# A change to a kernel

A Trainium2 kernel in raw Bass. Each change is traced through the code before it is run; then its result is given, and at the end why.

## The inputs

From the reference program:

~~~python
D_MODEL = 1024
BATCH = 1
SEQ = 512
DEPTH = 1
HEAD_DIM = 64
N_HEADS_NSA = 8
N_KV_NSA = 2
GROUP_NSA = N_HEADS_NSA // N_KV_NSA
N_HEADS_FOX = 8
MIX_WIDTH = (N_HEADS_NSA + N_HEADS_FOX) * HEAD_DIM
NSA_Q_W = N_HEADS_NSA * HEAD_DIM
NSA_KV_W = N_KV_NSA * HEAD_DIM
FOX_W = N_HEADS_FOX * HEAD_DIM
PROJ_SIZES = (NSA_Q_W, NSA_KV_W, NSA_KV_W, NSA_KV_W, NSA_KV_W, NSA_KV_W, NSA_KV_W,
              3 * N_HEADS_NSA, FOX_W, FOX_W, FOX_W, N_HEADS_FOX)
IN_WIDTH = sum(PROJ_SIZES)
D_FF = 2816
D_PLE = 256
ROPE_THETA = 500000.0
ROT_DIM = HEAD_DIM // 4
CMP_BLOCK = 32
CMP_STRIDE = 16
CMP_HIDDEN = 256
SEL_BLOCK = 64
SEL_TOPK = 16
WINDOW = 512
NSA_Q_BLOCK = 32
FOX_Q_BLOCK = 128
FORCED_SCORE = 1e6
EPS = 1e-6
NEG = -1e30
N_META = 16
HGRN_HEADS = 8
HGRN_EXPAND = 128
HGRN_FDIM = HGRN_HEADS * HGRN_EXPAND
HGRN_VDIM = D_MODEL
HGRN_HEAD_V = HGRN_VDIM // HGRN_HEADS
CONV_DIM = D_MODEL
CONV_WIDTH = 3
FFN_CONV_WIDTH = 3
CHUNK = 64
IN_TOTAL = sum(IN_SIZES)
def setup_inputs(seed=0):
    out = dict(first_inputs(seed))
    for name, value in second_inputs(seed + 1).items():
        if name != "x":
            out[name + "_2"] = value
    return out
def setup_inputs(seed=0):
    import zlib
    import numpy as np
    out = dict(_drawn_inputs(seed))
    spreads = {}
    factors = {'q_norm_nsa': 2.757,
     'k_norm_cmp': 3.819,
     'k_norm_slc': 5.796,
     'k_norm_win': 6.628,
     'cmp_pos_k': 8.0,
     'cmp_pos_v': 3.469,
     'ffn2_norm': 3.491,
     'ple_gate_norm': 6.872,
     'ple_norm': 2.844,
     'lb_param_2': 8.0,
     'attn_norm_w_2': 4.246,
     'hgrn_norm_w_2': 61.747,
     'ffn_norm_w_2': 26.692,
     'ffn_conv_b_2': 40.075,
     'final_norm_w_2': 7.79}
    for name, (base, spread) in spreads.items():
        noise = np.random.default_rng([zlib.crc32(name.encode()), seed]).standard_normal(out[name].shape)
        drawn = base * np.exp(spread * noise) if base else spread * noise
        out[name] = jnp.asarray(drawn.astype(out[name].dtype))
    for name, factor in factors.items():
        out[name] = (out[name] * factor).astype(out[name].dtype)
    return out
~~~

## The kernel

This version passes the check below. Parts that the changes do not touch are left out, as marked.

~~~python
from contextlib import ExitStack
import concourse.bass as bass
from concourse import mybir
F32 = mybir.dt.float32
F32R = mybir.dt.float32r
BF16 = mybir.dt.bfloat16
U8 = mybir.dt.uint8
ACT = mybir.ActivationFunctionType
ALU = mybir.AluOpType
AX_X = mybir.AxisListType.X
P = 128
D = 1024
KD = D // P
S = 512
M = 16
# ... lines 16 to 21 left out
NKV = 2
DP = 256
CB, CS = 32, 16
NC = (S - CB) // CS + 1
CH = 256
# ... lines 27 to 32 left out
VH = 8
HG = VH // 2
# ... lines 35 to 68 left out
        at = 0
# ... lines 70 to 86 left out
NSA_KEYS = [(b, t, g) for g in range(NKV) for b, t in enumerate((U_KS, U_KW))]
# ... lines 88 to 98 left out
def level_sequence():
    seq, b = [], 0
    for lv in range(-1, LEVELS):
        for n in range(VH):
# ... lines 103 to 109 left out
def level_updates():
    n, out = 0, {}
    for lv in range(-1, LEVELS):
        if lv >= 0:
            n += meta_updates(lv - 1)
            out[lv - 1, META] = n
        for g in range(2):
            n += 1
            out[lv, g] = n
# ... lines 119 to 125 stand in the diff
LEVEL_SEQ = level_sequence()
LEVEL_UP = level_updates()
FIRST_CP = 5
LEVEL_CP0 = sum(lv < FIRST_CP for lv, _, _ in LEVEL_SEQ)
P2 = 5
N_ROWS = sum(len(r) for r in ROWS[1:]) + 2 * len(HEAD_ROWS)
N_CONST = 7
SLAB = 212800
def build(nc, a, out):
    ctx = ExitStack()
    with ctx:
        place = {"end": 0}
        def area(nbytes):
            at = place["end"]
            place["end"] = at + (nbytes + 31) // 32 * 32
            return at
        base = (nc.sbuf_base + 31) // 32 * 32
        ctx.enter_context(nc.sbuf_tensor("slab", [P, SLAB // 4], F32))
        def at(name, shape, off, dt=F32):
            return nc.alloc_sbuf_tensor_at(name, shape, dt, offset=base + off)
        def sb(name, shape, dt=F32):
            n = 1 if dt == U8 else 2 if dt == BF16 else 4
            for x in shape[1:]:
                n *= x
            return at(name, shape, area(n), dt)
        h = sb("h", [P, KD, T])
        XN = area(2 * KD * T * 4)
        xh = at("xh", [P, KD, T], XN, F32R)
        xl = at("xl", [P, KD, T], XN + KD * T * 4, F32R)
        raw = sb("raw", [P, 2, UNIT])
        whi = sb("whi", [P, 2, UNIT], F32R)
        WLO = area(2 * UNIT * 4)
        wlo = at("wlo", [P, 2, UNIT], WLO, F32R)
        TMP = area(4 * T * 4)
        tmp = at("tmp", [P, 4, T], TMP)
        ident = sb("ident", [P, P])
        ident_b = sb("ident_b", [P, P], BF16)
        causal = sb("causal", [P, P], BF16)
        headones = sb("headones", [P, P])
        rot = sb("rot", [P, P])
        COS = area(2 * S * 4)
        cosb = at("cosb", [P, S], COS)
        sinb = at("sinb", [P, S], COS + S * 4)
        cmpneg = sb("cmpneg", [P, TT, 32], BF16)
        cmprow = sb("cmprow", [P, TT])
        levelmask = sb("levelmask", [P, 8, P], U8)
        cols = sb("cols", [P, 3, P])
        ones1 = sb("ones1", [P, 1])
        epsc = sb("epsc", [P, 1])
        warm = sb("warm", [P, 4])
        negones = sb("negones", [FL0 + NH, P])
        headsel = sb("headsel", [FL0 + NH, NH])
        forget_b = sb("forget_b", [FL0 + NH, 1])
        rbs = sb("rbs", [P, T])
        std = sb("std", [P, 112])
        rstd = sb("rstd", [P, 112])
        lb = sb("lb", [P, 2, 8])
        lbt = sb("lbt", [P, 4, 8])
        ttm = sb("ttm", [P, 2, VH, 8])
        AR = area(2 * FT * S * 4)
        act_h = at("act_h", [P, FT, S], AR, F32R)
        act_l = at("act_l", [P, FT, S], AR + FT * S * 4, F32R)
        x_tok = at("x_tok", [P, TT, D], AR)
        meta_tok = at("meta_tok", [M, D], AR + 16384)
        rows_t = at("rows_t", [P, 3, P], AR + 20480)
        levels_f = at("levels_f", [P, 8, P], AR + 22528)
        causal_f = at("causal_f", [P, P], AR + 26624)
        cmpneg_f = at("cmpneg_f", [P, TT, 32], AR + 27136)
# ... lines 194 to 205 stand in the diff
        kcr = at("kcr", [P, 64], R2 + 42496)
        vcmp = at("vcmp", [P, NKV, TT, HD], AR + U_KS * S * 4)
        cstat = sb("cstat", [P, 4, 2 * TT])
        gsig = at("gsig", [P, TT, 24], R2 + 43264)
        w2 = at("w2", [P, 2, 2, HD], R2 + 43776)
        stat = at("stat", [P, 4, 12], R2 + 44800)
        otok = at("otok", [P, TT, D], XN + 4096)
        qs = at("qs", [P, 2, S], AR + U_KC * S * 4, F32R)
        FOX_SLOT = (W_OUT1 + 1) % 2
        kfox = whi[:, FOX_SLOT, :].rearrange("p (e x s) -> p e x s", e=2, x=2)
# ... lines 216 to 218 left out
        cum = at("cum", [NH, S], R2 + 38912)
        osq = at("osq", [P, S], XN + 28672)
        kch = at("kch", [P, 2, 64], R2 + 40960, F32R)
        flg = [at("flg_ln", [NH, S], R2 + 30720), at("flg_log", [NH, S], R2 + 36864), at("flg_in", [NH, S], R2 + 28672)]
        gateT1 = at("gateT1", [FL0 + NH, S], R2 + 40960)
# ... lines 224 to 230 left out
        gateT = at("gateT", [P, KD, S], AR)
        eT = at("eT", [P, KD, T], XN + KD * T * 4)
        p_tok = at("p_tok", [P, TT, DP], COS)
        p_h = at("p_h", [P, 2, S], COS, F32R)
        p_l = at("p_l", [P, 2, S], XN, F32R)
        Q = at("Q", [P, VH, T], AR)
        Fg = at("Fg", [P, VH, T], AR + 16896)
        V = at("V", [P, TT + 1, D], AR + 33792)
        GA = at("GA", [P, KD, T], AR + 54272)
        YB = at("YB", [P, KD, T], AR + 71168)
        K = at("K", [P, VH, T], XN)
        Ad = at("Ad", [P, VH, S], XN + 16896)
        Am = sb("Am", [M, VH, M])
        Amx = at("Amx", [M, 2, S], COS)
        vmeta = at("vmeta", [M, 2, UC], COS)
        x_meta = at("x_meta", [P, KD, 48], COS + T * 4, F32R)
        Tev = at("Tev", [P, 4224], AR + 16896)
        Tod = at("Tod", [P, 4 * T], TMP)
        decays = at("decays", [P, UNIT], WLO + W_OUT2 % 2 * UNIT * 4)
        hgain = at("hgain", [P, KD, S], XN)
        y_tok = at("y_tok", [P, TT, D], AR + 4096)
        assert place["end"] <= SLAB, place["end"]
        ps = ctx.enter_context(nc.psum_tensor("ps", [P, 8, 512], F32))
        def sem(name):
            return ctx.enter_context(nc.semaphore(name))
# ... lines 256 to 313 left out
        k_hi = sem("k_hi")
        k_lo = sem("k_lo")
        q_hi = sem("q_hi")
        q_lo = sem("q_lo")
        fox_k_hi = sem("fox_k_hi")
        fox_k_lo = sem("fox_k_lo")
        fox_q_hi = sem("fox_q_hi")
        fox_q_lo = sem("fox_q_lo")
        vtr = sem("vtr")
        vf_ready = sem("vf_ready")
# ... lines 324 to 329 stand in the diff
        cmp_sq = sem("cmp_sq")
        cmp_step = sem("cmp_step")
        g_ready = sem("g_ready")
        gate_mm = sem("gate_mm")
        fl_step = sem("fl_step")
        fl_v = sem("fl_v")
        c_staged = sem("c_staged")
        score_done = sem("score_done")
        nmax_done = sem("nmax_done")
        cmax_done = sem("cmax_done")
# ... lines 340 to 398 left out
        def w_view(buf, slot, kt):
            return buf[:, slot, :].rearrange("p (k n) -> p k n", k=kt)
# ... lines 401 to 407 left out
        def made_decays(lv):
            n = S >> lv
            c = VH * (S // 2 - 2 * n)
            flat = Tod[:, 0:VH * n] if lv == 1 else decays[:, c:c + VH * n]
            return flat.rearrange("p (n b) -> p n b", n=VH)
# ... lines 413 to 435 left out
        def _(sp):
            def const(dst, src):
                sp.dma_start(dst, src).then_inc(const_in, 16)
            sp.dma_start(ident[:], a["k_ident"]).then_inc(ident_in, 16)
# ... lines 440 to 455 left out
                for half in range(2):
                    sp.dma_start(rows_t[r:r + 1, 2, half * HD:(half + 1) * HD], a[name]).then_inc(rows_in, 16)
                r += 1
            for dst, src in ((levels_f, "k_levels"), (causal_f, "k_causal"), (cmpneg_f, "k_cmpneg")):
                sp.dma_start(dst[:], a[src]).then_inc(masks_in, 16)
            def constants_in():
                const(headones[:], a["k_headones"])
                const(rot[:], a["k_rot"])
                const(cosb[:], a["k_cos"])
                const(sinb[:], a["k_sin"])
                const(cmprow[:], a["k_cmprow"])
                const(headsel[:], a["k_headsel"])
                const(forget_b[FL0:FL0 + NH, :], a["b_forget"].rearrange("a n -> n a"))
            def load(u, slot, kt, src):
                sp.wait_ge(lo_ready, u - 1)
                sp.dma_start(w_view(raw, slot, kt), src).then_inc(raw_in[slot], 16)
            def col_unit(name):
                w = a[name][0].rearrange("(k p) n -> p k n", p=P)
                return lambda c: w[:, :, bass.ds(c, UC)]
            def up(first, wa, wb):
                wa, wb = col_unit(wa), col_unit(wb) if isinstance(wb, str) else wb
                s = first % 2
                if first == 0:
                    load(2, s, KD, wa(UC))
# ... lines 480 to 501 left out
            def cmp_weights(n, half):
                w1_in = a[("cmp_k_w1", "cmp_v_w1")[n]][0].rearrange("(k p) n -> p k n", p=P)
                sp.dma_start(w1[:, n, 8 * half:8 * half + 8], w1_in[:, 8 * half:8 * half + 8]).then_inc(cmp_in[n], 16)
# ... lines 505 to 549 left out
        def _(pool):
# ... lines 551 to 553 left out
            def lo(u, slot, n=UNIT):
                pool.wait_ge(hi_ready, u + 1)
                for c in range(0, n, LO_PIECE):
                    d = slice(c, c + LO_PIECE)
# ... lines 558 to 566 left out
            for c in range(UNIT // LO_PIECE):
                d = slice(c * LO_PIECE, (c + 1) * LO_PIECE)
# ... lines 569 to 576 left out
            for dst, src in ((levelmask, levels_f), (causal, causal_f), (cmpneg, cmpneg_f), (ident_b, ident)):
# ... lines 578 to 588 left out
            def q_lo_of(n, q, u, ready, done):
                e = n % 2
                d, other = slice(e * HD, (e + 1) * HD), slice((1 - e) * HD, (2 - e) * HD)
# ... lines 592 to 636 left out
        def _(act):
            def hi(u, slot, landed, used=None, n=UNIT):
# ... lines 639 to 641 left out
                nc.scalar.activation(whi[:, slot, 0:n], raw[:, slot, 0:n], ACT.Copy).then_inc(hi_ready, 1)
# ... lines 643 to 656 left out
            def rounded(w, n, dst, gain, c0):
                act.wait_ge(h_ready, KD * w + n + 1)
                nc.scalar.activation(dst[:, n, c0:T], h[:, n, c0:T], ACT.Copy, scale=col(gain, n)).then_inc(xh_ready, 1)
# ... lines 660 to 662 left out
            def ffn_up(g, first, conv=False, ahead=0, last=True):
                def step(i, ahead):
# ... lines 665 to 673 left out
                    for j in range(2):
                        act.wait_ge(prod_done, FT * g + 2 * i + j + 1)
                        nc.scalar.activation(act_h[:, bass.ds(2 * i + j, 1), :],
                                             tmp[:, 2 + j:3 + j, 0:S], ACT.Copy).then_inc(acth_done, 1)
# ... lines 678 to 708 left out
            nc.scalar.activation(cols[:, 0, 0:KD], ps[:, 1, 0:KD], ACT.Copy).then_inc(cols_ready, 1)
            act.wait_ge(cols_ready, 1)
            def hi_first_two():
                act.wait_ge(raw_in[1], 16)
                nc.scalar.activation(whi[:, 1, :], raw[:, 1, :], ACT.Copy).then_inc(hi_ready, 2)
            def first_hi():
                act.wait_ge(raw_in[0], 16)
                for c in range(UNIT // LO_PIECE):
                    d = slice(c * LO_PIECE, (c + 1) * LO_PIECE)
                    piece = nc.scalar.activation(whi[:, 0, d], raw[:, 0, d], ACT.Copy)
                    piece.then_inc(hi_piece, 1)
            for n in range(KD):
                act.wait_ge(h_ready, n + 1)
                nc.scalar.activation(xh[:, n, M:T], ps[:, X_BANK[n], :], ACT.Copy, scale=col("ffn1_norm", n)).then_inc(xh_ready, 1)
# ... lines 723 to 733 left out
            for t in range(3):
                r = KD if t == 0 else 0
                nc.scalar.activation(cols[:, t, r:NROWS[t]], ps[:, 4, t * P + r:t * P + NROWS[t]], ACT.Copy).then_inc(cols_ready, 1)
            nc.scalar.activation(h[:, :, 0:M], ps[:, 4, 384:384 + KD * M].rearrange("p (n m) -> p n m", n=KD), ACT.Copy).then_inc(meta_ready, 1)
# ... lines 738 to 753 left out
                nc.scalar.activation(tmp[:, 0, 0:S], uT[:, t, :], ACT.Square).then_inc(usq, 1)
            def head_std(n):
                act.wait_ge(ussq, n + 1)
                if n:
                    act.wait_ge(unorm, n)
                nc.scalar.activation(tmp[:, 1, 0:S], ps[:, SUM_BANK, :], ACT.Sqrt, bias=epsc[:, 0:1], scale=1.0 / HD).then_inc(ustd, 1)
            def windows(t, kind):
                for par in range(2):
                    for g in range(NKV):
# ... lines 763 to 768 stand in the diff
                        if of == g:
                            nc.scalar.activation(ksel[e * HD:(e + 1) * HD, g, b, 0, :], uT[g * HD:(g + 1) * HD, t, :], ACT.Copy).then_inc(k_hi, 1)
            def values(n):
                act.wait_ge(vtr, n + 1)
                nc.scalar.activation(vtok[:, :, n * P:(n + 1) * P], ps[:, turn_bank(n), :].rearrange("p (i d) -> p i d", i=TT),
                                     ACT.Copy).then_inc(v_ready, 1)
            def fox_values(b):
                act.wait_ge(tiles_done, tile0(W_IN1) + 12 + 8 + b + 1)
                for i in range(2 * (b % 2), 2 * (b % 2) + 2):
                    nc.scalar.activation(vtok[:, i, 2 * P + b // 2 * UC:2 * P + (b // 2 + 1) * UC], ps[:, b, i % 2 * UC:(i % 2 + 1) * UC],
                                         ACT.Copy, scale=rstd[:, 1 + i:2 + i]).then_inc(vf_ready, 1)
            def stage_q(n):
                d = slice(n % 2 * HD, (n % 2 + 1) * HD)
                nc.scalar.activation(qs[d, n % 2, :], uT[d, U_QA + n // 2, :], ACT.Copy).then_inc(q_hi, 1)
            def stage_fox_q(n):
                d = slice(n % 2 * HD, (n % 2 + 1) * HD)
                nc.scalar.activation(qfox[d, n % 2, :], uT[d, U_QF + n // 2, :], ACT.Copy).then_inc(fox_q_hi, 1)
# ... lines 786 to 794 left out
            head_std(2)
            head_square_of(3)
            hi_one(GATE_UNIT, KD * P)
            head_std(3)
            head_square_of(4)
            head_std(4)
            head_square_of(5)
            act.wait_ge(rope_step, 3)
            windows(U_KC, 0)
            hi_one(W_IN1 + 6)
# ... lines 805 to 810 stand in the diff
            head_std(7)
            head_square_of(8)
# ... lines 813 to 820 stand in the diff
            for c in range(3):
                nc.scalar.activation(gsig[:, :, GATE_OF[c]:24:3], ps[:, SMALL_BANK, 0:TT * 24].rearrange("p (i n) -> p i n", i=TT)[:, :, c:24:3],
                                     ACT.Sigmoid).then_inc(g_ready, 1)
            act.wait_ge(fl_v, 2)
            nc.scalar.activation(flg[1][:], flg[0][:], ACT.Exp).then_inc(fl_step, 1)
# ... lines 826 to 831 stand in the diff
                    nc.scalar.activation(hid[:, 1 - n, mt, :, 0:NC], ps[:, SMALL_BANK, c0:c0 + NKV * NC].rearrange("p (g n) -> p g n", g=NKV),
                                         ACT.Silu).then_inc(hid_ready, 1)
            hi_one(W_IN1 + 10)
            head_square_of(10)
            keys_hi(1)
            head_std(10)
            head_square_of(11)
            act.wait_ge(cmp_mm, 2)
            nc.scalar.activation(kcsq[:], ps[:, SMALL_BANK, HID0:HID0 + 64], ACT.Square).then_inc(cmp_sq, 1)
            hi_one(W_IN1 + 11)
# ... lines 842 to 844 left out
            nc.scalar.activation(kcr[:], ps[:, SMALL_BANK, HID0 + 192:HID0 + 256], ACT.Sqrt, bias=epsc[:, 0:1], scale=1.0 / HD).then_inc(cmp_sq, 1)
# ... lines 846 to 855 left out
            nc.scalar.activation(kch[:, 0, :], kcmp[:], ACT.Copy).then_inc(k_hi, 1)
            act.wait_ge(vcmp_zero, 1)
            for i in range(TT):
                r = slice(32 * i, 32 * i + 32)
                nc.scalar.activation(vcmp[r, :, i, :], ps[r, SMALL_BANK, HID0 + 64:HID0 + 192].rearrange("p (g d) -> p g d", g=NKV),
                                     ACT.Copy).then_inc(vcmp_ready, 1)
# ... lines 862 to 881 left out
            for s in range(NS + LAG_T):
# ... lines 883 to 907 left out
                if s >= LAG_T:
# ... lines 909 to 913 left out
                    nc.scalar.activation(probT[:, q % 3, 0:i + 1, :],
                                         ps[:, 3 + q % 3, 0:(i + 1) * P].rearrange("p (k q) -> p k q", k=i + 1),
                                         ACT.Copy).then_inc(ptev_done, 1)
# ... lines 917 to 921 left out
            for n in range(KD):
                act.wait_ge(otr, n + 1)
                gain = col("out_norm_nsa", n) if n < 4 else col("out_norm_fox", n - 4)
                nc.scalar.activation(mixh[:, n, M:T], ps[:, 4 + n % 4, :], ACT.Copy, scale=gain).then_inc(xh_ready, 1)
# ... lines 926 to 933 left out
            for e in range(2):
                nc.scalar.activation(p_h[:, e, :], ps[:, 4 + e, :], ACT.Copy).then_inc(ph_ready, 1)
            ffn_up(1, W_UP2, ahead=1, last=False)
            for n in range(KD):
                act.wait_ge(tiles_done, tile0(W_PLP) + n + 1)
                nc.scalar.activation(eT[:, n, M:T], ps[:, E_BANK[n], :], ACT.Copy).then_inc(e_ready, 1)
# ... lines 940 to 971 left out
            nc.scalar.activation(x_meta[:, :, 0:32], xh[:, :, 0:32].bitcast(F32), ACT.Copy).then_inc(xm_made, 1)
            nc.scalar.activation(x_meta[:, :, 32:48], xl[:, :, 0:M].bitcast(F32), ACT.Copy).then_inc(xm_made, 1)
# ... lines 974 to 988 left out
            def meta_rest(u):
# ... lines 990 to 992 left out
                nc.scalar.activation(vmeta[:, u % 2, :], ps[32:32 + M, 3 * (u % 2), 0:UC], ACT.Copy).then_inc(vm_copied, 1)
# ... lines 994 to 1000 left out
            for g in range(VH // 2):
                heads = slice(2 * g, 2 * g + 2)
                nc.scalar.activation(K[:, heads, :], Fg[:, heads, :], ACT.Copy, scale=-1.0, bias=1.0).then_inc(k_made, 1)
            hi_one(W_IN2 + 37)
            for idx, (lv, n, bank) in enumerate(LEVEL_SEQ):
                if FIRST_CP <= lv < 7:
                    act.wait_ge(lev_mm, idx + 1)
                    w = 1 << lv
                    for r in range(0, P, 2 * w):
                        last = nc.scalar.activation(Ad[r:r + w, n, :].rearrange("p (i t) -> p i t", i=TT)[:, :, r + w:r + 2 * w],
                                                    ps[r:r + w, bank, :].rearrange("p (i t) -> p i t", i=TT)[:, :, r + w:r + 2 * w], ACT.Copy)
                    last.then_inc(lev_cp, 1)
                if lv >= 7:
# ... lines 1014 to 1016 left out
                    nc.scalar.activation(dst, ps[:, bank, 0:w], ACT.Copy).then_inc(lev_cp, 1)
# ... lines 1018 to 1025 left out
            def out_rounded(n):
                act.wait_ge(normed, n + 1)
                nc.scalar.activation(out2h[:, n, :], GA[:, n, :], ACT.Copy).then_inc(xh_ready, 1)
            for n in range(VH + 3):
                if n < VH:
# ... lines 1031 to 1033 left out
                    nc.scalar.activation(Amx[:, n % 2, :], ps[0:M, 2 + n % 2, :], ACT.Copy).then_inc(amx_cp, 1)
# ... lines 1035 to 1040 left out
                if n in range(1, VH + 1):
# ... lines 1042 to 1052 left out
            for n in range(KD):
# ... lines 1054 to 1056 left out
                nc.scalar.activation(hgain[:, n, :], h[:, n, M:T], ACT.Copy, scale=col("final_norm_w_2", n)).then_inc(hg_ready, 1)
# ... lines 1058 to 1061 left out
            for i in range(TT):
                act.wait_ge(fT, i + 1)
                nc.scalar.activation(y_tok[:, i, 0:S], ps[:, i, :], ACT.Copy, scale=rstd[:, 1 + i:2 + i]).then_inc(f_ready[0], 1)
        @block.vector
        def _(dve):
# ... lines 1067 to 1201 left out
            def positions(n, kind):
                dve.wait_ge(blk_cp, 4 * (n + 1))
                t, r = column("cmp_pos_v" if kind else "cmp_pos_k")
                pos = cols[:, t, r:r + 16].unsqueeze(2).to_broadcast([P, 16, NC])
                for g in range(NKV):
                    nc.vector.tensor_tensor(blk[:, kind, :, g, 0:NC], blk[:, kind, :, g, 0:NC], pos, ALU.add).then_inc(blk_ready, 1)
            for n in range(5):
                take(n)
            dve.wait_ge(const_in, 16 * N_CONST)
# ... lines 1211 to 1223 left out
            head_norm(4)
            take(9)
            rope(2)
            head_norm(5)
            dve.wait_ge(tiles_done, used_count(GATE_UNIT))
            nc.vector.tensor_tensor(gateT1[:], ps[0:FL0 + NH, 2, :], rbs[0:FL0 + NH, M:T], ALU.mult).then_inc(u_ready, 1)
            positions(1, 0)
            rope(3)
            take_fox(0)
# ... lines 1233 to 1239 stand in the diff
            take_fox(2)
            dve.wait_ge(gate_mm, 1)
            dve.wait_ge(fl_v, 1)
            nc.vector.memset(hid[:], 0.0).then_inc(hid_zero, 1)
            nc.vector.scalar_tensor_tensor(flg[0][:], flg[2][:], -1.0, flg[2][:], ALU.mult, ALU.min).then_inc(fl_v, 1)
            rope(6)
            head_norm(7)
            take_fox(3)
            head_norm(8)
            take_fox(4)
            head_norm(9)
            take_fox(5)
# ... lines 1252 to 1257 stand in the diff
            for i in range(TT):
                gc = gsig[:, i, :].rearrange("p (n c) -> p n c", c=3)[:, :, GATE_OF[0]]
                nc.vector.tensor_scalar(gc, gc, cmprow[:, i:i + 1], None, ALU.mult).then_inc(gc_ready, 1)
            take_fox(6)
            head_norm(10)
            take_fox(7)
            head_norm(11)
            dve.wait_ge(vtr, 1)
            dve.wait_ge(fl_v, 4)
# ... lines 1267 to 1275 left out
            nc.vector.scalar_tensor_tensor(kcmp[:], ps[:, SMALL_BANK, HID0:HID0 + 64], col("k_norm_cmp"), kcr[:], ALU.mult, ALU.mult).then_inc(cmp_step, 1)
# ... lines 1277 to 1356 left out
            for half in range(2):
                for i in range(TT):
                    nc.vector.tensor_scalar(diag[:, half, i, :], ident[:], rstd[:, 2 * i + half:2 * i + half + 1], None,
# ... lines 1360 to 1486 left out
            for u in range(4):
                dve.wait_ge(tiles_done, used_count(W_IN2 + 32 + u))
                dve.wait_ge(vm_copied, u + 1)
                f = slice(u * UC, (u + 1) * UC)
# ... lines 1491 to 1512 left out
            nc.vector.memset(Am[:], 0.0).then_inc(am_zero, 1)
            dve.wait_ge(am_zero, 1)
            idx = 0
            def select(lv, last):
                nonlocal idx
                while True:
# ... lines 1519 to 1521 left out
                    if lv < 7 and n == META:
                        nc.vector.copy_predicated(Am[:], levelmask[0:M, lv + 1, 0:M].unsqueeze(1).to_broadcast([M, VH, M]),
                                                  ps[0:M, bank, 0:VH * M].rearrange("p (n m) -> p n m", n=VH)).then_inc(lev_sel, 1)
# ... lines 1525 to 1535 left out
            def meta_update(lv):
# ... lines 1537 to 1539 left out
                elif H < M:
                    mb = M // (2 * H)
                    mt = pairs(Fg, 0, M, 1)[:, :, :, :, 0] if lv == 0 else \
                        ttm[:, lv % 2, :, 0:2 * mb].rearrange("p n (b e) -> p n b e", e=2)
                    mk = pairs(K, 0, M, H)[:, :, :, 0, :]
                    link(nc.vector.tensor_tensor(mk, mk, mt[:, :, :, 1].unsqueeze(3).to_broadcast([P, VH, mb, H]), ALU.mult))
                    if 2 * H < M:
                        mq = pairs(Q, 0, M, H)[:, :, :, 1, :]
                        link(nc.vector.tensor_tensor(mq, mq, mt[:, :, :, 0].unsqueeze(3).to_broadcast([P, VH, mb, H]), ALU.mult))
                        link(nc.vector.tensor_tensor(ttm[:, (lv + 1) % 2, :, 0:mb], mt[:, :, :, 0], mt[:, :, :, 1], ALU.mult))
                assert up_n[0] == LEVEL_UP[lv, META]
            for lv in range(-1, LEVELS):
                H = 1 << max(lv, 0)
                for g in range(2):
                    heads = slice(HG * g, HG * (g + 1))
# ... lines 1555 to 1589 left out
            def meta_gated():
                gain = col("hgrn_norm_w_2")
                heads = lambda x: x.rearrange("p (n m) -> p n m", n=VH)
# ... lines 1593 to 1598 left out
            for n in range(VH + 2):
                if n == 1:
                    meta_gated()
                if n < VH:
                    head_scaled(n)
                if n in range(1, VH + 1):
# ... lines 1605 to 1623 left out
        def _(pe):
            mm = nc.tensor.matmul
            def products(j, e, slot, xs, splits, banks, k):
                wh, wl = w_view(whi, slot, KD), w_view(wlo, slot, KD)
                for q, (w, x) in enumerate(((wh, xs[0]), (wl, xs[0]), (wh, xs[1]))):
                    for c0, n, b in splits:
                        last = mm(ps[:, j * banks + b, 0:n], w[:, k, e * P:(e + 1) * P], x[:, k, c0:c0 + n],
# ... lines 1631 to 1676 left out
            def norm_sums(m, x_only, at_=0, total=3):
# ... lines 1678 to 1680 left out
                for i, c0 in enumerate(c0s):
                    last = mm(ps[:, SSQ, f + i:f + i + 1], tmp[:, total, c0:c0 + P], ones1[:], start=True, stop=True)
# ... lines 1683 to 1686 left out
            def spread(colof, x_only, bank):
                if x_only:
                    for i in range(TT):
                        last = mm(ps[:, bank, i * P:(i + 1) * P], colof(1 + i).to_broadcast([P, P]), ident[:], start=True, stop=True)
                    return last
                mm(ps[:, bank, 0:M], colof(0)[0:M].to_broadcast([M, P]), ident[0:M, 0:M], start=True, stop=True)
                for i in range(TT):
                    c = M + i * P
                    while c < M + (i + 1) * P:
# ... lines 1696 to 1698 left out
                        last = mm(ps[:, bank + b, c - b * HB:end - b * HB], colof(1 + i).to_broadcast([P, P]),
                                  ident[:, at_:at_ + end - c], start=True, stop=True)
# ... lines 1701 to 1719 left out
            def ffn_down(g, first, conv=False):
# ... lines 1721 to 1736 left out
                def unit(u, slot, k, start=False, stop=False):
# ... lines 1738 to 1740 left out
                    for n in range(KD):
                        if start:
                            bank_free(n)
                        for e in range(2):
                            for q, (w, x) in enumerate(((wh, act_h), (wl, act_h), (wh, act_l))):
                                last = mm(ps[:, n, :], w[:, e, n * P:(n + 1) * P],
# ... lines 1747 to 1764 left out
            nc.tensor.transpose(ps[:, 1, 0:KD], rows_t[0:KD, 0, :], ident[0:KD, 0:KD]).then_inc(colsT, 1)
            for n in range(KD):
# ... lines 1767 to 1770 left out
                for i in range(TT):
                    last = nc.tensor.transpose(ps[:, X_BANK[n], i * P:(i + 1) * P], x_tok[:, i, n * P:(n + 1) * P], ident[:])
                last.then_inc(xT, 1)
            pe.wait_ge(setup, 3)
            mm(ps[:, 0, 0:1], ident[:], ones1[:], start=True, stop=True).then_inc(tiles_done, 1)
# ... lines 1776 to 1789 left out
            for t in range(3):
                nc.tensor.transpose(ps[:, 4, t * P:t * P + NROWS[t]], rows_t[0:NROWS[t], t, :], ident[0:NROWS[t], 0:NROWS[t]])
            for n in range(KD):
                last = nc.tensor.transpose(ps[:, 4, 384 + n * M:384 + (n + 1) * M], meta_tok[:, n * P:(n + 1) * P], ident[0:M, 0:M])
# ... lines 1794 to 1803 left out
            def gate_tile():
# ... lines 1805 to 1807 left out
                for k in range(KD):
                    for q, (w, x) in enumerate(((gh, xh), (gl, xh), (gh, xl))):
                        last = mm(ps[:, 2, :], w[:, k, :], x[:, k, M:T], start=(k == 0 and q == 0), stop=(k == KD - 1 and q == 2))
# ... lines 1811 to 1816 left out
            def fox_values(b):
# ... lines 1818 to 1822 left out
                for i in range(2 * (b % 2), 2 * (b % 2) + 2):
                    for k in range(KD):
                        for q, (w, x) in enumerate(((wh, xh), (wl, xh), (wh, xl))):
                            last = mm(ps[:, b, i % 2 * UC:(i % 2 + 1) * UC], x[:, k, M + i * P:M + (i + 1) * P], w[:, k, :],
                                      start=(k == 0 and q == 0), stop=(k == KD - 1 and q == 2))
                last.then_inc(tiles_done, 1)
            def square_sum(n):
# ... lines 1830 to 1832 left out
                mm(ps[:, SUM_BANK, :], headones[:], tmp[:, 0, 0:S], start=True, stop=True).then_inc(ussq, 1)
            def turned(n):
                t = ROPED[n]
                if t in NORMED:
                    pe.wait_ge(unorm, NORMED.index(t) + 1)
                else:
                    pe.wait_ge(u_ready, taken(t))
                if n >= 2:
                    pe.wait_ge(rope_step, 3 * n - 4)
                mm(ps[:, turn_bank(n), :], rot[:], uT[:, t, :], start=True, stop=True).then_inc(urot, 1)
            def hidden(n):
# ... lines 1844 to 1854 stand in the diff
                for i in range(TT):
                    last = nc.tensor.transpose(ps[:, SMALL_BANK, i * 24:(i + 1) * 24], gateT1[0:24, i * P:(i + 1) * P], ident[0:24, 0:24])
                last.then_inc(gate_mm, 1)
            def compressed():
                pe.wait_ge(hid_ready, 4)
                pe.wait_ge(cmp_out_in, 32)
                for e in range(2):
                    for kt in range(2):
                        last = mm(ps[e * HD:(e + 1) * HD, SMALL_BANK, HID0:HID0 + 64], w2[:, 0, kt, :],
                                  hid[:, 0, kt, :, :].rearrange("p g n -> p (g n)"), start=(kt == 0), stop=(kt == 1))
                last.then_inc(cmp_mm, 1)
                for g in range(NKV):
                    c0 = HID0 + 64 + 64 * g
                    for i in range(TT):
                        for kt in range(2):
                            last = mm(ps[32 * i:32 * i + 32, SMALL_BANK, c0:c0 + 64], hid[:, 1, kt, g, :], w2[:, 1, kt, :],
                                      start=(kt == 0), stop=(kt == 1))
                last.then_inc(cmp_mm, 1)
            def compressed_sum():
                pe.wait_ge(cmp_sq, 1)
                mm(ps[:, SMALL_BANK, HID0 + 192:HID0 + 256], headones[:], kcsq[:], start=True, stop=True).then_inc(cmp_mm, 1)
            def values(n):
# ... lines 1877 to 1880 left out
                for i in range(TT):
                    last = nc.tensor.transpose(ps[:, turn_bank(n), i * P:(i + 1) * P], uT[:, t, i * P:(i + 1) * P], ident[:])
                last.then_inc(vtr, 1)
            in_tile(4)
            pe.wait_ge(const_in, 16 * N_CONST)
# ... lines 1886 to 1892 left out
            square_sum(3)
            turned(1)
            in_tile(8)
            square_sum(4)
            turned(2)
            in_tile(9)
            square_sum(5)
            gate_tile()
            turned(3)
            fox_tile(0)
# ... lines 1903 to 1908 stand in the diff
            fox_tile(2)
            square_sum(7)
            turned(6)
            fox_tile(3)
# ... lines 1913 to 1918 stand in the diff
            square_sum(10)
            compressed()
            fox_tile(7)
            square_sum(11)
            compressed_sum()
            fox_values(0)
            square_sum(12)
            values(0)
            fox_values(1)
# ... lines 1928 to 1931 left out
            for s in range(NS + LAG_V):
                if s < NS:
# ... lines 1934 to 1951 left out
                    if b == CMP:
                        mm(out_, ident_b[:], cmpneg[:].rearrange("p i k -> p (i k)"), start=True, stop=False, skip_group_check=True)
                        for t in range(TT):
                            for x in range(2):
                                last = mm(out_[:, 32 * t:32 * t + 32], q_[:, e, t * P:(t + 1) * P], kch[:, x, 32 * it:32 * it + 32],
                                          start=False, stop=(x == 1), skip_group_check=True)
                    else:
                        mm(ps[:, s % 3, w - P:w], ident_b[:], causal[:], start=True, stop=False, skip_group_check=True)
                        keys = [kfox[:, e, x, 0:w] if b == FOX else ksel[:, it, b, x, 0:w] for x in range(2)]
                        if b == FOX:
                            mm(out_, negsel[:, n % 4, :], csplit[:, 0:w], start=False, stop=False, skip_group_check=True)
                        for x in range(2):
                            last = mm(out_, q_[:, e, i * P:(i + 1) * P], keys[x], start=False, stop=(x == 1), skip_group_check=True)
                    last.then_inc(score_done, 1)
                if LAG_T <= s < NS + LAG_T:
# ... lines 1967 to 1975 left out
                    for k in range(i + 1):
                        last = nc.tensor.transpose(ps[:, 3 + q % 3, k * P:(k + 1) * P], prob[:, q % 3, k * P:(k + 1) * P], ident[:])
                    last.then_inc(trans_done, 1)
                if s >= LAG_V:
# ... lines 1980 to 1985 left out
                    if b == CMP:
                        if n == 0:
                            pe.wait_ge(vcmp_ready, TT)
                        last = mm(ps[:, 6 + q % 2, 0:TT * HD], probT[:, q % 3, 0, :], vcmp[:, n // 4].rearrange("p i d -> p (i d)"),
                                  start=True, stop=True)
                    else:
                        v0 = 2 * P + 2 * HD * (n // 2) if b == FOX else b * P + HD * (n // 4)
                        for k in range(i + 1):
                            last = mm(o, probT[:, q % 3, k, :], vtok[:, k, v0:v0 + 2 * HD], start=(k == 0), stop=(k == i))
                    last.then_inc(pv_done, 1)
            def turned_out(n):
                if n >= 4:
                    pe.wait_ge(xl_ready, 2 * KD + n - 3)
                for i in range(TT):
                    pe.wait_ge(diag_made, n // 4 * TT + i + 1)
                    last = mm(ps[:, 4 + n % 4, i * P:(i + 1) * P], otok[:, i, n * P:(n + 1) * P], diag[:, n // 4, i, :],
# ... lines 2002 to 2026 left out
            for e in range(2):
                for i in range(TT):
                    last = nc.tensor.transpose(ps[:, 4 + e, i * P:(i + 1) * P], p_tok[:, i, e * P:(e + 1) * P], ident[:])
# ... lines 2030 to 2033 left out
            def embed(n, first, second):
                parts = [((wh, p_h), (wl, p_h)), ((wh, p_l),)]
                for part in range(2):
                    if not (first, second)[part]:
                        continue
                    for k in range(2):
                        for q, (w, x) in enumerate(parts[part]):
                            last = mm(ps[:, E_BANK[n], :], w[:, k, n * P:(n + 1) * P], x[:, k, :],
# ... lines 2042 to 2070 left out
            for u in range(4):
# ... lines 2072 to 2076 left out
                for g in range(TT + 1):
                    c0 = 0 if g == 0 else M + (g - 1) * P
                    for k in range(KD):
                        if g == 0:
                            if u == 0 and k == 0:
                                pe.wait_ge(xm_made, 2)
                            mm(ps[0:48, 3 * (u % 2), 0:UC], x_meta[:, k, :], wh[:, k, :], start=(k == 0), stop=False, skip_group_check=True)
                            mm(ps[0:32, 3 * (u % 2), 0:UC], xh[:, k, 0:32], wl[:, k, :], start=False, stop=(k == KD - 1), skip_group_check=True)
                            continue
                        for q, (w, x) in enumerate(((wh, xh), (wl, xh), (wh, xl))):
                            last = mm(ps[:, 3 * (u % 2) + g // 2, g % 2 * UC:(g % 2 + 1) * UC], x[:, k, c0:c0 + P], w[:, k, :],
# ... lines 2088 to 2091 left out
            for idx, (lv, n, bank) in enumerate(LEVEL_SEQ):
                if lv < 0:
                    pe.wait_ge(k_made, VH // 2 if n == META else n // 2 + 1)
# ... lines 2095 to 2109 left out
                xc = lambda i, k=1: slice(M + i * P, M + (i + k) * P)
                if n == META:
                    for m in range(VH):
                        last = mm(ps[0:M, bank, m * M:(m + 1) * M], K[:, m, 0:M], Q[:, m, 0:M], start=True, stop=True)
                elif lv < 7:
                    for i in range(TT):
                        last = mm(ps[:, bank, i * P:(i + 1) * P], K[:, n, xc(i)], Q[:, n, xc(i)], start=True, stop=True)
                elif lv == 7:
                    for i in range(2):
                        last = mm(ps[:, bank, i * P:(i + 1) * P], K[:, n, xc(2 * i)], Q[:, n, xc(2 * i + 1)], start=True, stop=True)
                else:
                    for i in range(2):
                        last = mm(ps[:, bank, i * 2 * P:(i + 1) * 2 * P], K[:, n, xc(i)], Q[:, n, xc(2, 2)], start=True, stop=True)
                last.then_inc(lev_mm, 1)
            pe.wait_ge(lev_up, LEVEL_UP[LEVELS - 1, META])
            pe.wait_ge(lev_cp, (LEVELS - FIRST_CP) * VH)
            pe.wait_ge(lev_sel, LEVEL_CP0)
            def meta_scores(n):
                if n >= 2:
                    pe.wait_ge(amx_cp, n - 1)
                mm(ps[0:M, 2 + n % 2, :], K[:, n, 0:M], Q[:, n, M:T], start=True, stop=True).then_inc(amx_mm, 1)
            def head_out(n):
                f = slice(n * P, (n + 1) * P)
# ... lines 2133 to 2135 left out
                for i in range(TT):
                    mm(o[:, i * P:(i + 1) * P], Ad[:, n, i * P:(i + 1) * P], V[:, 1 + i, f], start=(i == 0), stop=False, skip_group_check=True)
                for i in range(2):
                    mm(o[:, (2 * i + 1) * P:(2 * i + 2) * P], Tod[:, 64 + n * 256 + i * P:64 + n * 256 + (i + 1) * P], V[:, 1 + 2 * i, f],
                       start=False, stop=False, skip_group_check=True)
                for i in range(2):
                    for t in range(2):
                        c0 = 128 + n * 512 + i * 256 + t * P
                        mm(o[:, (2 + t) * P:(3 + t) * P], Tev[:, c0:c0 + P], V[:, 1 + i, f], start=False, stop=False, skip_group_check=True)
                pe.wait_ge(amx_cp, n + 1)
                for i in range(TT):
                    last = mm(o[:, i * P:(i + 1) * P], Amx[:, n % 2, i * P:(i + 1) * P], V[0:M, 0, f], start=False, stop=True, skip_group_check=True)
                last.then_inc(o2_mm, 1)
            def head_turned(n):
# ... lines 2150 to 2152 left out
                for i in range(TT):
                    last = nc.tensor.transpose(ps[:, 6, i * P:(i + 1) * P], K[:, n, M + i * P:M + (i + 1) * P], ident[:])
# ... lines 2155 to 2161 left out
            for n in range(VH):
                last = mm(ps[:, 7, n * M:(n + 1) * M], V[0:M, 0, n * P:(n + 1) * P], Am[:, n, :], start=True, stop=True)
            last.then_inc(meta_mm, 1)
            pe.wait_ge(lo_ready, W_OUT2 + 1)
            for n in range(VH + 2):
                if n < VH:
                    head_out(n)
                if n == 0:
                    pe.wait_ge(meta_sq, 1)
                    mm(ps[:, 7, P:2 * P], ones1[:, 0:1].to_broadcast([P, P]), rbs[:, 0:P], start=True, stop=True).then_inc(meta_mm, 1)
                if n + 2 < VH:
# ... lines 2173 to 2194 left out
            def turned_gain(e, i):
                for c in range(4):
                    last = nc.tensor.transpose(ps[:, 4 * e + i, c * P:(c + 1) * P], hgain[:, 4 * e + c, i * P:(i + 1) * P], ident[:])
# ... lines 2198 to 2213 left out
def constants():
    import numpy as np
    f = np.float32
    r = np.arange(P)
    out = {"k_ident": np.eye(P, dtype=f)}
    out["k_causal"] = np.where(r[None, :] > r[:, None], f(NEG), f(0))
    out["k_headones"] = (r[:, None] // HD == r[None, :] // HD).astype(f)
    rot_dim = HD // 4
    half = rot_dim // 2
    turn = np.zeros((P, P), f)
    cos, sin = np.ones((P, S), f), np.zeros((P, S), f)
    inv = (500000.0 ** (-np.arange(0, rot_dim, 2, dtype=np.float64) / rot_dim)).astype(f)
    ang = (np.arange(S, dtype=f)[None, :] * inv[:, None]).astype(f)
    for b in range(0, P, HD):
        for j in range(half):
            turn[b + half + j, b + j] = -1.0
            turn[b + j, b + half + j] = 1.0
            for d in (j, half + j):
                cos[b + d], sin[b + d] = np.cos(ang[j]), np.sin(ang[j])
    out["k_rot"], out["k_cos"], out["k_sin"] = turn, cos, sin
    t = np.arange(S).reshape(TT, P).T
    n = np.arange(32)
    seen = (n[None, None, :] < NC) & (CS * n[None, None, :] + CB - 1 <= t[:, :, None])
    out["k_cmpneg"] = np.where(seen, f(0), f(NEG)).astype(f)
    out["k_cmprow"] = (t >= CB - 1).astype(f)
    out["k_headsel"] = np.concatenate([np.eye(NH, dtype=f), np.zeros((FL0 - NH, NH), f), np.eye(NH, dtype=f)])
    lev = np.zeros((P, 8, P), f)
    lev[:, 0] = np.eye(P, dtype=f)
    for l in range(7):
        w = 1 << l
        same = r[:, None] // (2 * w) == r[None, :] // (2 * w)
        lev[:, l + 1] = same & (r[:, None] // w % 2 == 0) & (r[None, :] // w % 2 == 1)
    out["k_levels"] = lev
    return out
def kernel(**inputs):
    import numpy as np
# ... lines 2250 to 2253 left out
    for name, v in [(n, inputs[n]) for n in _IN] + list(constants().items()):
        v = np.ascontiguousarray(v)
        arrays["in_" + name] = v
        a[name] = nc.dram_tensor("in_" + name, v.shape, mybir.dt.from_np(v.dtype), kind="ExternalInput").ap()
    out = nc.dram_tensor("out", (1, S, D), F32, kind="ExternalOutput").ap()
    build(nc, a, out)
    return run(nc, [arrays], core_ids=[0]).results[0]["out"]
~~~

## The check

Each version is built for the chip and then run in the instruction-level simulator with its race detector on. The run must end, and the outputs must be finite and agree with the reference within bounds. A version can fail by a data race, a semaphore race, a deadlock, NaN or inf, wrong values, a read of memory that it has not written, or a refusal by the build. The simulator fills memory that was never written with NaN and refuses most reads of bytes that still belong to an earlier tile.

## Change 1, to the kernel above

~~~diff
--- before.py
+++ after.py
@@ -119,7 +119,7 @@
     out[LEVELS - 1, META] = n
     return out
 SUM_BANK, SMALL_BANK = 4, 7
-HID0 = 128
+HID0, PART0 = 128, 256
 META = -1
 E_BANK = [6, 7, 0, 1, 4, 5, 6, 7]
 X_BANK = [2, 3, 4, 5, 6, 7, 2, 3]
@@ -194,12 +194,13 @@
         uT = at("uT", [P, U_N, S], AR)
         R2 = AR + U_N * S * 4
         w1 = at("w1", [P, 2, 16, CH], R2)
-        blk = at("blk", [P, 2, 16, NKV, 32], R2 + 32768)
+        blk = at("blk", [P, 2, 16, NKV, NC], R2 + 32768)
         vtok = at("vtok", [P, TT, 768], R2)
         ksel = at("ksel", [P, NKV, 2, 2, S], R2 + 12288, F32R)
         prob = at("prob", [P, 3, S], R2 + 28672)
         probT = at("probT", [P, 3, TT, P], R2 + 34816)
         diag = at("diag", [P, 2, TT, P], R2 + 28672)
+        hpart = [at(f"hpart{kind}", [P, CH], R2 + 32768 + 4096 * kind + 2048) for kind in range(2)]
         hid = at("hid", [P, 2, 2, NKV, 32], R2 + 40960)
         kcmp = at("kcmp", [P, 64], R2 + 41984)
         kcsq = at("kcsq", [P, 64], R2 + 42240)
@@ -324,6 +325,8 @@
         v_ready = sem("v_ready")
         blk_cp = sem("blk_cp")
         blk_ready = sem("blk_ready")
+        hid_part = sem("hid_part")
+        hpart_cp = sem("hpart_cp")
         hid_mm = sem("hid_mm")
         hid_ready = sem("hid_ready")
         cmp_mm = sem("cmp_mm")
@@ -763,6 +766,12 @@
                         s0 = uT[g * HD:(g + 1) * HD, t, par:par + 1]
                         win = bass.AP(tensor=s0.tensor, offset=s0.offset, ap=[s0.ap[0], [2, CB // 2], [CS, NC]])
                         nc.scalar.activation(blk[par * HD:(par + 1) * HD, kind, :, g, 0:NC], win, ACT.Copy).then_inc(blk_cp, 1)
+            def hidden_parts(n):
+                act.wait_ge(hid_part, n + 1)
+                for e in range(2):
+                    r = slice(64 * e, 64 * e + NKV * NC)
+                    last = nc.scalar.activation(hpart[1 - n][r, :], ps[r, SMALL_BANK, PART0:PART0 + CH], ACT.Copy)
+                last.then_inc(hpart_cp, 1)
             def keys_hi(g):
                 for b, t, of in NSA_KEYS:
                     for e in range(2):
@@ -805,6 +814,7 @@
             head_std(5)
             hi_one(W_IN1 + 7)
             head_square_of(6)
+            hidden_parts(0)
             hi_one(W_IN1 + 8)
             head_std(6)
             head_square_of(7)
@@ -813,8 +823,8 @@
             hi_one(W_IN1 + 9)
             head_std(8)
             head_square_of(9)
+            hidden_parts(1)
             act.wait_ge(rope_step, 3 * len(ROPED))
-            act.wait_ge(hid_mm, 4)
             keys_hi(0)
             head_std(9)
             act.wait_ge(gate_mm, 1)
@@ -826,6 +836,7 @@
             act.wait_ge(fl_step, 1)
             nc.scalar.activation(flg[0][:], flg[1][:], ACT.Ln, bias=1.0).then_inc(fl_step, 1)
             act.wait_ge(hid_zero, 1)
+            act.wait_ge(hid_mm, 4)
             for n in range(2):
                 for mt in range(2):
                     c0 = HID0 + HD * (2 * n + mt)
@@ -1233,7 +1244,7 @@
             rope(4)
             take_fox(1)
             dve.wait_ge(u_ready, 11)
-            dve.wait_ge(hid_mm, 2)
+            dve.wait_ge(hid_part, 1)
             nc.vector.tensor_scalar(flg[2][:], gateT1[FL0:FL0 + NH, :], forget_b[FL0:FL0 + NH, 0:1], None, ALU.add).then_inc(fl_v, 1)
             rope(5)
             head_norm(6)
@@ -1252,6 +1263,7 @@
             dve.wait_ge(fl_step, 2)
             nc.vector.scalar_tensor_tensor(flg[1][:], flg[2][:], 0.0, flg[0][:], ALU.min, ALU.subtract).then_inc(fl_v, 1)
             dve.wait_ge(fl_v, 3)
+            dve.wait_ge(hid_mm, 2)
             nc.vector.tensor_tensor_scan(cum[:], ones1[0:8, 0:1].to_broadcast([8, S]), flg[1][:], 0.0,
                                          ALU.mult, ALU.add).then_inc(fl_v, 1)
             dve.wait_ge(g_ready, 3)
@@ -1844,11 +1856,21 @@
                 kind = 1 - n
                 pe.wait_ge(cmp_in[kind], 32)
                 pe.wait_ge(blk_ready, 2 * (n + 1))
+                if n:
+                    pe.wait_ge(hpart_cp, n)
+                for kt in range(16):
+                    r = slice(64 * (kt % 2), 64 * (kt % 2) + NKV * NC)
+                    last = mm(ps[r, SMALL_BANK, PART0:PART0 + CH], blk[:, kind, kt].rearrange("p g n -> p (g n)"), w1[:, kind, kt, :],
+                              start=(kt < 2), stop=(kt >= 14))
+                last.then_inc(hid_part, 1)
+            def hidden_sum(n):
+                pe.wait_ge(hpart_cp, n + 1)
                 for mt in range(2):
                     c0 = HID0 + HD * (2 * n + mt)
-                    for kt in range(16):
-                        last = mm(ps[:, SMALL_BANK, c0:c0 + NKV * NC], w1[:, kind, kt, mt * P:(mt + 1) * P], blk[:, kind, kt, :, 0:NC],
-                                  start=(kt == 0), stop=(kt == 15))
+                    for e in range(2):
+                        r = slice(64 * e, 64 * e + NKV * NC)
+                        last = mm(ps[:, SMALL_BANK, c0:c0 + NKV * NC], hpart[1 - n][r, mt * P:(mt + 1) * P], ident[r, r],
+                                  start=(e == 0), stop=(e == 1))
                     last.then_inc(hid_mm, 1)
             def gates_turned():
                 pe.wait_ge(u_ready, 11)
@@ -1903,6 +1925,7 @@
             hidden(0)
             turned(4)
             fox_tile(1)
+            hidden_sum(0)
             square_sum(6)
             turned(5)
             gates_turned()
@@ -1913,6 +1936,7 @@
             square_sum(8)
             hidden(1)
             fox_tile(4)
+            hidden_sum(1)
             square_sum(9)
             fox_tile(5)
             fox_tile(6)
~~~

### Trace

1. Hunks in order.
- H1: adds `PART0 = 256`.
- H2: `blk` becomes [P, 2, 16, NKV, NC], with NC = (512-32)//16+1 = 31. Adds `hpart[kind]` [P, 256] f32 at R2+32768+4096*kind+2048.
- H3: new semaphores `hid_part`, `hpart_cp`.
- H4: ACT `hidden_parts(n)` copies bank 7, cols 256:512, rows 0:62 and 64:126, into `hpart[1-n]`.
- H5: ACT calls `hidden_parts(0)` after `head_square_of(6)`.
- H6: ACT calls `hidden_parts(1)`; `wait_ge(hid_mm, 4)` before `keys_hi(0)` goes.
- H7: `wait_ge(hid_mm, 4)` before the Silu loop.
- H8: DVE wait before the `flg[2]` write becomes `hid_part >= 1`.
- H9: DVE waits `hid_mm >= 2` before the `cum` scan.
- H10: PE `hidden` swaps operands, two row groups in bank 7; new `hidden_sum` adds them through `ident`.
- H11, H12: calls `hidden_sum(0)`, `hidden_sum(1)`.

2. Byte map, offsets from R2. One kind of `blk` was 16*2*32*4 = 4096 B; it is now 16*2*31*4 = 3968 B. Kind 0: 32768–36736. Kind 1: 36736–40704. `hpart[0]`: 34816–35840. `hpart[1]`: 38912–39936. `w1` kind 0: 0–16384, kind 1: 16384–32768. `ksel`: 12288–28672. `flg[2]`: 28672–30720. `flg[0]`: 30720–32768. `flg[1]`: 36864–38912. `cum`: 38912–40960. Does each `hpart[kind]` still sit inside its own kind despite the stale 4096 stride? 34816–35840 lies in 32768–36736; 38912–39936 lies in 36736–40704. Both do. No space grows.

3. Operands. In `hidden`, lhsT is `blk[:, kind, kt]` flattened "(g n)": with the last dim 31 it is contiguous, 62 columns. rhs is [128, 256], the output 62 partitions starting at 0 or 64, 256 columns, inside one bank. In `hidden_sum`, lhsT `hpart[r, 128 cols]` and rhs `ident[r, r]` both start at partition 0 or both at 64; `ident[64:126, 64:126]` is a 62×62 identity; the output is [128, 62]. All f32, SBUF in, PSUM out. ACT copies start at partitions 0 and 64 on both sides. Each is legal.

4. Accumulation in `hidden`. kt=0 rows 0:62 start; kt=1 rows 64:126 start; kt=2..15 alternate, stop at 14 and 15. Can kt=1 clear kt=0's bits? The Trainium skill, "PSUM — Partial Sum Buffer", states that a start clears bits only in the quadrants the matmul writes. kt=0 covers quadrants 0–1, kt=1 quadrants 2–3, so the groups are independent. Even kt sum into rows 0:62, odd kt into rows 64:126; `hidden_sum` adds the halves transposed into [hidden, (g n)], the old layout.

5. Columns of bank 7. `c0 = 128 + 64*(2n+mt)`: 128, 192 for n=0; 256, 320 for n=1. `hidden(1)` writes 256:512 and leaves the n=0 sums at 128:254 untouched; clearing bits does not change data. `hidden_sum(1)` overwrites 256:382 only after `pe.wait_ge(hpart_cp, 2)`. `hidden(1)` overwrites the n=0 parts only after `pe.wait_ge(hpart_cp, 1)`. `gates_turned` writes 0:96 after `hidden_sum(0)`, which waited `hpart_cp >= 1`. Values survive.

6. Semaphore counts. `hid_part`: 1 after `hidden(0)`, 2 after `hidden(1)`, one producer. `hpart_cp`: 1, 2, on the second copy of each call; ACT's queue is strict FIFO, so the first copy precedes it. `hid_mm`: 2 after `hidden_sum(0)`, 4 after `hidden_sum(1)`, the same totals as before.

7. Deadlock? PE blocks in `hidden_sum(0)` until ACT reaches `hidden_parts(0)`. ACT needs before it `head_std(5)` (`ussq >= 6`, from `square_sum(5)`, earlier on PE), `hi_one(W_IN1 + 7)` and `head_square_of(6)`. PE's `square_sum(6)` follows directly and already needed that square. For n=1, ACT passes `head_square_of(9)` first, and PE's `square_sum(9)` directly after `hidden_sum(1)` needed the same. The new waits add no later ACT point except the copies, which need only `hid_part`. No cycle forms.

8. `hpart` writes over `blk`. `hidden_parts(0)` writes kind 1 bytes after `hid_part >= 1`, which completes all 16 reads of `blk[:, 1]`, themselves behind `blk_ready`. The same holds for kind 0 at `hid_part >= 2`. Rows 62:64 and 126:128 of `hpart` are neither written nor read.

9. Removed waits. `keys_hi(0)` overwrites `w1` bytes; `hidden_parts(1)` just before it waits `hid_part >= 2`, the completion of the last `w1` read. `flg[2]` overwrites `w1` kind 1, last read by `hidden(0)`; `hid_part >= 1` closes it. `flg[0]` follows on DVE. `cum` overlaps `hpart[1]`, read by `hidden_sum(0)`; H9 closes that. `flg[1]` lies in kind 1, written behind `fl_v`. `blk` kind 0 ends at 36736, below `flg[1]`.

10. Sigmoid reads of bank 7. ACT reads `ps[:, SMALL_BANK, 0:96]` after `act.wait_ge(gate_mm, 1)`, incrementing `g_ready`. Before the change, `act.wait_ge(hid_mm, 4)` stood ahead of `keys_hi(0)` and so ahead of these reads: every PE write to bank 7 had completed. Now the wait sits after the Sigmoids. What orders them against `hidden_sum(1)`, which writes bank 7 cols 256:382 on all 128 partitions? PE issues it after `fox_tile(4)` once `hpart_cp >= 2`; it waits for no `g_ready`. On ACT, between `hidden_parts(1)` and the Sigmoids stand `rope_step`, `keys_hi(0)`, `head_std(9)` and `gate_mm`. `head_std(9)` runs `act.wait_ge(ussq, 10)`. That count comes from `square_sum(9)`, which PE issues directly after `hidden_sum(1)`. The Trainium skill, "TensorE: Matmul & The Clock Gate", states that matmuls start and end in program order. So `ussq >= 10` implies `hidden_sum(1)` has finished, and the suspicion closes on that wait.

11. Other bank 7 pairs. ACT's copy n=1 reads after `hid_part >= 2`; PE's next bank 7 write waits `hpart_cp >= 2`. `compressed()` waits `hid_ready >= 4`, after the Sigmoids and Silus on ACT. The banks of `fox_tile` and `turn_bank` are left out.

12. Row tiles in `hidden_sum`. For mt=0, e=0 takes rows 0:62 and e=1 rows 64:126, both writing `ps[:, 7, c0:c0+62]` on all quadrants, back to back, with no wait. The tile row comes from the operands' start partition, so these are row tiles 0 and 64, each with K=62, at most 64 rows. The Trainium skill, "PSUM — Partial Sum Buffer", states that different row tiles may not access one bank at once, that software must synchronise them, and that such a pair raises a collision. `hid_mm` increments only after e=1, and PE waits on nothing between e=0 and e=1, nor between mt=0's e=1 and mt=1's e=0. In-order start and end does not prevent overlap. The old `hidden` used the full 128 rows throughout. The pair is unordered on every schedule, first in `hidden_sum(0)`.

13. Weighing. Layout, operands, counts, aliasing and values close in steps 2–11. The open fault is step 12: two TensorE writes from row tiles 0 and 64 into bank 7 with nothing between them. The forecast is a PSUM bank conflict at the first `hidden_sum`; a pass follows only if the checker treats queue order as sufficient for this pair.

Verdict before the run: it fails with a data race (chance of passing: 42 in 100).

### Result

The version failed with a data race.

~~~text
PsumBankConflict: PSUM bank conflict (core 0): PE WRITE(ps) and the earlier PE WRITE(ps) both use PSUM bank 7, partitions 0-31, and nothing orders them: the earlier instruction is PE instruction #1985 and engine PE is only synchronized with PE instructions through #1959. PSUM collision: two Tensor Engine matmuls from different row tiles (stationary operands at SBUF partitions 0 and 64, tiling mode 64x128) write the same PSUM bank quadrant (partitions 0-127 and 0-127) without ordering. The PE array runs different row tiles of one tiling mode concurrently; on trn2 this is NRT error 1004 (PSUM_COLLISION) at 4 or more fp32 columns per matmul and silently wrong sums at 1-2 columns.
Prior Instruction I-6348 :  PE Matmult wait:S[hpart_cp]>=1 out=[dt.float32@ps_set+3712:[[4096, 128], [1, 62]]] in=[dt.float32@ident_56_set:[[128, 62], [1, 62]], dt.float32@hpart1_96_set:[[256, 62], [1, 128]]] start_tensor_calc=True stop_tensor_calc=False tile_size=(64, 128) tile_position=(0, 0) 
Current Instruction I-6349 :  PE Matmult out=[dt.float32@ps_set+3712:[[4096, 128], [1, 62]]] in=[dt.float32@ident_56_set+8256:[[128, 62], [1, 62]], dt.float32@hpart1_96_set+16384:[[256, 62], [1, 128]]] start_tensor_calc=False stop_tensor_calc=True tile_size=(64, 128) tile_position=(64, 0)  update:S[hid_mm]++1
~~~

## Trying a fix

Step 12 of the trace found this fault. The prior matmul, at `tile_position=(0, 0)`, is `e=0` of `hidden_sum(0)`; the current one, at `(64, 0)`, is `e=1`. One repair has PE wait for completion at each change of row tile in bank 7; the one below also waits before `gates_turned`.

~~~diff
--- before.py
+++ after.py
@@ -328,4 +328,5 @@
         hid_part = sem("hid_part")
         hpart_cp = sem("hpart_cp")
+        hid_half = sem("hid_half")
         hid_mm = sem("hid_mm")
         hid_ready = sem("hid_ready")
@@ -1868,11 +1869,16 @@
                 for mt in range(2):
                     c0 = HID0 + HD * (2 * n + mt)
+                    pe.wait_ge(hid_mm, 2 * n + mt)
                     for e in range(2):
                         r = slice(64 * e, 64 * e + NKV * NC)
                         last = mm(ps[:, SMALL_BANK, c0:c0 + NKV * NC], hpart[1 - n][r, mt * P:(mt + 1) * P], ident[r, r],
                                   start=(e == 0), stop=(e == 1))
+                        if e == 0:
+                            last.then_inc(hid_half, 1)
+                            pe.wait_ge(hid_half, 2 * n + mt + 1)
                     last.then_inc(hid_mm, 1)
             def gates_turned():
                 pe.wait_ge(u_ready, 11)
+                pe.wait_ge(hid_mm, 2)
                 for i in range(TT):
                     last = nc.tensor.transpose(ps[:, SMALL_BANK, i * 24:(i + 1) * 24], gateT1[0:24, i * P:(i + 1) * P], ident[0:24, 0:24])
~~~

Each `e=0` matmul completes before its `e=1` is issued, and `hid_mm` closes the step from one `mt` to the next. `hid_half` runs through 1, 2, 3, 4 and `hid_mm` keeps its totals of 2 and 4. Every new wait names a count raised earlier in the PE queue, so none can deadlock. The risks are one more semaphore against the limit and a fault elsewhere in the change that this conflict hid, such as the reuse of the `blk` bytes. Both look small. Chance of passing: 85 in 100.

The patched version passed the check.

The run confirms that waits at the changes of row tile inside `hidden_sum` clear the conflict, with the rest of change 1 kept; the patched version was not run on a chip. This is a cure. It gives up the overlap of neighbouring matmuls there. `pe.wait_ge(hid_mm, 2 * n + mt)` asks for 0 at its first use and orders nothing there. The wait in `gates_turned` was not tested alone. The need for it is not shown: the message speaks of row tiles "of one tiling mode", and those transposes take 24 rows, not a 64-row tile.

## Why change 1 failed

The rule stands in the message and in the Trainium skill, "PSUM — Partial Sum Buffer": two row tiles of one tiling mode may not write one bank quadrant at once, and software must order them. The passing kernel's `hidden` wrote these columns with full 128-row operands, so it had no row tiles to keep apart.

At 62 fp32 columns per matmul, that skill page gives error 1004 on a chip too (not run).

The trace in hindsight. Step 12 decided it, and it holds. The result settles step 13's doubt: queue order does not order this pair. Step 7 rested partly on the left-out waits of `square_sum`, and step 11 left the banks of `fox_tile` and `turn_bank` open. The patched version keeps the moved `hid_mm` waits of steps 9 and 10 and passes with them, so no second fault showed behind the first.

To carry over. When two matmuls of one tiling mode run on different row tiles (their operands start at different SBUF partitions, here 0 and 64) and write the same PSUM bank quadrant, check that a wait on the first one's completion or an explicit drain orders them; TensorE program order does not separate row tiles.
